# A change to a kernel

A Trainium2 kernel in raw Bass. Each change is traced through the code before it is run; then its result is given, and at the end why.

## The inputs

From the reference program:

~~~python
D_MODEL = 1024
BATCH = 1
SEQ = 256
DEPTH = 2
CHUNK = 64
Q_BLOCK = 128
EPS = 1e-6
A_HEADS = 8
A_HEAD_DIM = 64
A_WIDTH = A_HEADS * A_HEAD_DIM
KV_LATENT = 128
IDX_HEADS = 8
IDX_DIM = 64
TOPK_MAX = 256
B_WIDTH = D_MODEL - A_WIDTH
B_GROUPS = 4
B_GROUP_DIM = B_WIDTH // B_GROUPS
SGU_CHUNK = 128
POOL_WINDOWS = (2, 4, 8, 16)
C_GROUPS = len(POOL_WINDOWS)
C_GROUP_DIM = D_MODEL // C_GROUPS
N_GROUPS = 4
EXPERTS_PER_GROUP = 8
N_EXPERTS = N_GROUPS * EXPERTS_PER_GROUP
TOP_K_IN_GROUP = 2
D_EXPERT = 256
IN_SIZES = (A_WIDTH, KV_LATENT, IDX_HEADS * IDX_DIM, IDX_DIM, IDX_HEADS, B_WIDTH, B_WIDTH)
D_IN = sum(IN_SIZES)
IN_OFFSETS = tuple(int(o) for o in np.cumsum(IN_SIZES)[:-1])
N_EVEN = (DEPTH + 1) // 2
N_ODD = DEPTH // 2
kernel_name = "hybrid_dsa_sgu_pool_hmoe_trunk"
_drawn_inputs = setup_inputs
def setup_inputs(seed: int = 0) -> dict:
    key = jax.random.key(seed)
    ks = iter(jax.random.split(key, 32))
    f32 = jnp.float32
    D = D_MODEL
    def nrm(shape, scale):
        return jax.random.normal(next(ks), shape, f32) * scale
    def gain(shape):
        return 1.0 + 0.02 * jax.random.normal(next(ks), shape, f32)
    return {
        "x": nrm((BATCH, SEQ, D), 1.0),
        "c": nrm((BATCH, D), 1.0),
        "w_mod": nrm((DEPTH, D, 6 * D), 0.5 * D ** -0.5),
        "b_mod": nrm((DEPTH, 6 * D), 0.02),
        "norm_mix": gain((DEPTH, D)),
        "norm_ffn": gain((DEPTH, D)),
        "w_in": nrm((N_EVEN, D, D_IN), D ** -0.5),
        "kv_norm": gain((N_EVEN, KV_LATENT)),
        "w_kv_up": nrm((N_EVEN, KV_LATENT, 2 * A_HEAD_DIM), KV_LATENT ** -0.5),
        "sgu_norm": gain((N_EVEN, B_WIDTH)),
        "w_s": nrm((N_EVEN, B_GROUPS, SGU_CHUNK, SGU_CHUNK), SGU_CHUNK ** -0.5),
        "b_s": gain((N_EVEN, B_GROUPS, SGU_CHUNK)),
        "w_o": nrm((N_EVEN, D, D), D ** -0.5),
        "w_pool": nrm((N_ODD, C_GROUPS, C_GROUP_DIM, C_GROUP_DIM), C_GROUP_DIM ** -0.5),
        "pool_scale": gain((N_ODD, D)),
        "w_gr": nrm((DEPTH, D, N_GROUPS), D ** -0.5),
        "b_gr": nrm((DEPTH, N_GROUPS), 0.01),
        "w_er": nrm((DEPTH, D, N_EXPERTS), D ** -0.5),
        "b_er": nrm((DEPTH, N_EXPERTS), 0.01),
        "w_gate": nrm((DEPTH, N_EXPERTS, D, D_EXPERT), D ** -0.5),
        "w_up": nrm((DEPTH, N_EXPERTS, D, D_EXPERT), D ** -0.5),
        "w_down": nrm((DEPTH, N_EXPERTS, D_EXPERT, D), D_EXPERT ** -0.5),
        "norm_out": gain((D,)),
    }
def setup_inputs(seed=0):
    import zlib
    import numpy as np
    out = dict(_drawn_inputs(seed))
    spreads = {}
    factors = {'norm_mix': 3.066,
     'norm_ffn': 4.151,
     'kv_norm': 8.0,
     'sgu_norm': 8.0,
     'b_s': 7.337,
     'pool_scale': 5.902,
     'b_gr': 5.43,
     'b_er': 6.461,
     'norm_out': 2.812}
    for name, (base, spread) in spreads.items():
        noise = np.random.default_rng([zlib.crc32(name.encode()), seed]).standard_normal(out[name].shape)
        drawn = base * np.exp(spread * noise) if base else spread * noise
        out[name] = __import__('jax').numpy.asarray(drawn.astype(out[name].dtype))
    for name, factor in factors.items():
        out[name] = (out[name] * factor).astype(out[name].dtype)
    return out
~~~

## The kernel

This version passes the check below. Parts that the changes do not touch are left out, as marked.

~~~python
from contextlib import ExitStack
import concourse.bass as bass
from concourse import mybir
F32 = mybir.dt.float32
F32R = mybir.dt.float32r
I32 = mybir.dt.int32
ALU = mybir.AluOpType
ACT = mybir.ActivationFunctionType
AX = mybir.AxisListType.X
P = 128
EPS = 1e-6
CHUNK = 64
# ... lines 13 to 16 left out
def trunk(nc, x, c, w_mod, b_mod, norm_mix, norm_ffn, w_in, kv_norm, w_kv_up, sgu_norm, w_s, b_s, w_o,
          w_pool, pool_scale, w_gr, b_gr, w_er, b_er, w_gate, w_up, w_down, norm_out, out):
    T, D = x.shape[1:]
    L, NE, _, FE = w_gate.shape
# ... lines 21 to 25 left out
    HALF = 512
# ... lines 27 to 35 left out
    with ExitStack() as ctx:
# ... lines 37 to 41 left out
        XS = 4
        ring = sb("ring", [P, CH * KT * HALF])
        dn_w = sb("dn_w", [P, 2, FT, D])
        UT = 2
        UN = KT // UT
        parts = sb("parts", [P, 2, 2, UT, HALF], F32R)
# ... lines 48 to 51 left out
        gates = sb("gates", [P, 4, D])
# ... lines 53 to 55 left out
        before = sb("before", [P, P])
        slot_no = sb("slot_no", [P, SLOTS])
        rows = sb("rows", [9, D])
# ... lines 59 to 83 left out
        def gu_at(s):
            return ring[:, s * KT * HALF:(s + 1) * KT * HALF].rearrange("p (w k f) -> p w k f", w=2, k=KT)
# ... lines 86 to 107 left out
        xn_parts = parts[:].rearrange("p b h k n -> p (b h k n)").rearrange("p (h t d) -> p h t d", h=2, t=TT)
# ... lines 109 to 117 left out
        act_s = hflat[:, 1024:1536].rearrange("p (b t f) -> p b t f", b=2, t=FT)
        actT = hflat[:, 1536:1792].rearrange("p (b t s) -> p b t s", b=2, t=FT)
        PAD = 16
        hp, sA, sB = ar(0, 2176, k=8), ar(2176, 2176, k=8), ar(4352, 2176, k=8)
        wpool = dn_w[:, 0].rearrange("p t d -> p (t d)").rearrange("p (g t n) -> p g t n", g=4, t=2)
        def v3(a, n):
            return rt[:, a:a + TT * n].rearrange("p (t n) -> p t n", t=TT)
        rt_gd, rt_ge, rt_dd, rt_q, rt_m = rt[:, 74:82], rt[:, 82:90], rt[:, 260:262], rt[:, 262:264], rt[:, 110:112]
# ... lines 126 to 134 stand in the diff
        def arrivals(n):
            return 16 * sum(chunk_dmas[i] for i in range(n % CH, n + 1, CH))
# ... lines 137 to 143 stand in the diff
        names = """c_in x_in early_in small_in late_in consts c_tanh csb_ready
            chunk_done acc_dve scaled acc_pool xn_part1 xn_part2 wpool_in mod_kept col_done col_kept ab_ready
            square_sum mean_sq inv_rms xn_ready xT_done hT_act hT_dve x_ready
            ws_turned wsT_copied wsT_ready gain_row gain_ready
            qi_done qi_kept kv_sq kv_ms kv_inv wkv_ready kv_ready kt_turned kiT_ready kvnT_ready
            kup_done kup_kept q_done q_kept v_done v_kept v_poly v_tanh ln_ms ln_inv vln_ready
            u_done u_kept u_poly u_tanh u_ready score_done score_relu score_added
            att_done att_shift att_exp att_ready p_turned pT_ready pv_done cat_act cat_dve
            mix_done sgu_done bT_ready
            lg_done g_shift e_group e_pair_in e_pair asg_ready tot_done tot_ready off_done
            sel_ready comb_ready xg_done xg_act xg_dve win_ready comb_turned combT_ready
            row_done pool_ready y_turned ysl_act ysl_dve out_ready out_stored dve_own pool_own""".split()
        S = {n: sem(n) for n in names}
        chunk_in = [sem(f"chunk_in{i}") for i in range(CH)]
        gu_in = [[sem(f"gu_in{l}_{i}") for i in range(XS)] for l in range(L)]
        dn_in = [[sem(f"dn_in{l}_{i}") for i in range(2)] for l in range(L)]
        E = [{n: sem(f"{n}{l}") for n in ("xw_part1", "xw_ready", "part1_ready", "parts_ready", "unit_done", "part2_kept",
                                          "gu_ready", "gu_tanh", "gl_ready", "act_ready", "act_turned", "actT_ready",
                                          "down_done", "y_act", "y_dve", "y_last_act", "y_last_dve")} for l in range(L)]
        def head_at(place):
            return 2 * (place % (H // 2)) + place // (H // 2)
        def xslot(j):
            return (FIRST + j) % XS
        EARLY, SMALL, LATE = 4, 14, 4 * L
        block = ctx.enter_context(nc.Block())
        @block.sync
        def _(sp):
            sp.dma_start(cs[:, 0, :], c.rearrange("b (p k) -> p (b k)", p=P)).then_inc(S["c_in"], 16)
            for t in range(TT):
                sp.dma_start(x_res[:, t, :], x[0, t * P:(t + 1) * P, :]).then_inc(S["x_in"], 16)
            win_in = w_in[0].rearrange("(p k) n -> p k n", k=KT)
            def chunk(n):
                kind, what = plan[n]
                dst, arrived = chunk_at(n), chunk_in[n % CH]
                if kind == "mod":
                    l, v = mods[what // 2]
                    a = v * D + (what % 2) * HALF
                    sp.dma_start(dst, w_mod[l].rearrange("(p k) n -> p k n", k=KT)[:, :, a:a + HALF]).then_inc(arrived, 16)
                elif kind == "out":
                    sp.dma_start(dst, w_o[0].rearrange("(k p) n -> p k n", p=P)[:, :, what * HALF:(what + 1) * HALF]
                                 ).then_inc(arrived, 16)
                elif what == "kv":
                    sp.dma_start(dst[:, :, 0:LAT], win_in[:, :, KV0:KV0 + LAT]).then_inc(arrived, 16)
                    sp.dma_start(dst[:, :, LAT:LAT + 72], win_in[:, :, KI0:KI0 + 72]).then_inc(arrived, 16)
                else:
                    a = {"qi": QI0, "q": Q0, "v": V0, "u": U0}[what]
                    sp.dma_start(dst, win_in[:, :, a:a + HALF]).then_inc(arrived, 16)
            for n in range(FIRST):
# ... lines 192 to 194 left out
            def gate_up(l, s, e):
                for w, src in enumerate((w_gate, w_up)):
                    sp.dma_start(gu_at(s)[:, w], src[l][bass.ds(e, 1)].rearrange("o (p k) f -> p (o k) f", k=KT)
                                 ).then_inc(gu_in[l][s], 16)
            def down(l, b, e):
                sp.dma_start(dn_w[:, b], w_down[l][bass.ds(e, 1)].rearrange("o (p t) d -> p (o t) d", t=FT)
                             ).then_inc(dn_in[l][b], 16)
            def expert_at(j):
                return sp.value_load(eid_i[0:1, bass.ds(j, 1)], min_val=0, max_val=NE - 1)
            for l in range(L):
                for j in range(XS):
                    sp.wait_ge(S["chunk_done"], (FIRST, len(plan))[l] - CH + 1 + j)
                    gate_up(l, xslot(j), j)
                    if l == 1 and j == 2:
                        sp.wait_ge(S["mix_done"], 10)
                    if j >= 2:
                        down(l, j % 2, j - 2)
                sp.wait_ge(S["win_ready"], l + 1)
                groups = sp.value_load(grp_i[0:1, l:l + 1], min_val=0, max_val=(PASSES - 1) * NE // XS) + NE // XS
                with sp.Fori(1, groups) as i:
                    for b in range(XS):
                        e = expert_at(i * XS + b)
                        sp.wait_ge(E[l]["parts_ready"], i * (XS * UN) + UN * (b + 1 - XS))
                        gate_up(l, xslot(b), e)
                        e = expert_at(i * XS + (b - 2))
                        sp.wait_ge(E[l]["down_done"], i * XS + (b - 3))
                        down(l, b % 2, e)
                sp.wait_ge(E[l]["down_done"], groups * XS - 3)
                down(l, 0, NE - 2)
                sp.wait_ge(E[l]["down_done"], groups * XS - 2)
                down(l, 1, NE - 1)
                if l == 0:
                    for n in range(FIRST, len(plan)):
                        if n < FIRST + XS:
                            sp.wait_ge(E[l]["parts_ready"], groups * (XS * UN) + UN * (n - FIRST + 1 - XS))
# ... lines 230 to 232 left out
                        if n == FIRST + 1:
# ... lines 234 to 240 left out
        def _(pool):
# ... lines 242 to 256 left out
            for n, (dst, src) in enumerate(((bias_col[:, 0], b_mod[0].rearrange("(v p k) -> p v k", v=6, k=KT)),
# ... lines 258 to 260 left out
                             (rows[0:1], b_mod[0:1, 2 * D:3 * D]), (rows[1:2], b_mod[0:1, 5 * D:6 * D]),
                             (rows[2:3], b_mod[1:2, 2 * D:3 * D]), (rows[3:4], b_mod[1:2, 5 * D:6 * D]),
                             (rows[4:5], pool_scale[0:1]), (rows[5:6], norm_out.rearrange("(o d) -> o d", o=1)),
                             (rows[6:7], norm_mix[1:2]), (rows[7:9], b_mod[1, 0:2 * D].rearrange("(v d) -> v d", v=2)),
# ... lines 265 to 270 left out
                pool.dma_start(dst, src, allow_slow_non_contiguous=True).then_inc(S["early_in" if n < EARLY else "small_in"], 16)
                if n == EARLY - 1:
                    power(0)
            for l in range(L):
                for dst, src in ((wroute[:, l, :, 0:NG], w_gr[l].rearrange("(p k) n -> p k n", k=KT)),
# ... lines 276 to 278 left out
                    pool.dma_start(dst, src).then_inc(S["late_in"], 16)
# ... lines 280 to 297 left out
            def add_up(ms):
                for m in ms:
                    w = chunk_at(chunk_no["mod", m])
                    pool.wait_ge(S["scaled"], BY_POOL.index(m) + 1)
                    done(pool.tensor_tensor(w[:, 0:4, :], w[:, 0:4, :], w[:, 4:8, :], ALU.add))
                    done(pool.tensor_tensor(w[:, 0:2, :], w[:, 0:2, :], w[:, 2:4, :], ALU.add))
                    pool.tensor_tensor(w[:, 0, :], w[:, 0, :], w[:, 1, :], ALU.add).then_inc(S["acc_pool"], 1)
            def split_tokens(l):
                pool.wait_ge(S["xn_part1"], l + 1)
                for t in range(TT):
                    ins = pool.tensor_tensor(xn_parts[:, 1, t], xn[:, t, :], xn_parts[:, 0, t].bitcast(F32), ALU.subtract)
                ins.then_inc(S["xn_part2"], 1)
            def gates_by_slot(l):
                pool.wait_ge(S["sel_ready"], l + 1)
                for t in range(TT):
                    pool.tensor_scalar(comb2[:, t, :], slot_no[:], slot2[:, t:t + 1], gate2[:, t:t + 1], ALU.is_equal, ALU.mult)
                    done(pool.tensor_scalar(comb[:, t, :], slot_no[:], slot1[:, t:t + 1], gate1[:, t:t + 1], ALU.is_equal, ALU.mult))
                    ins = pool.tensor_tensor(comb[:, t, :], comb[:, t, :], comb2[:, t, :], ALU.add)
                ins.then_inc(S["comb_ready"], 1)
# ... lines 317 to 329 stand in the diff
        def _(pe):
            def arrived(key):
                n = chunk_no[key]
                pe.wait_ge(chunk_in[n % CH], arrivals(n))
                return chunk_at(n)
            def turned(src, t, k, natural):
                return src[:, t, k * P:(k + 1) * P] if natural else src[:, t, :].rearrange("p (q k) -> p k q", k=KT)[:, k]
# ... lines 337 to 345 stand in the diff
                    pe.wait_ge(S["pT_ready"], 6)
                wide = vec in GATE
                o = bank[m % 2][:, :] if wide else bank[m % 2][0:1, :]
                if vec in ROW_BIAS:
                    r = ROW_BIAS[vec]
                    pe.matmul(o, row_sel[:, r, :] if wide else ident[0:9, r:r + 1],
                              rows[:, half * HALF:(half + 1) * HALF], start=True, stop=False)
                for k in range(on_pe(m)):
                    pe.matmul(o, csb[:, k, :] if wide else cs[:, 2, k:k + 1], w[:, k, :],
                              start=(k == 0 and vec not in ROW_BIAS), stop=False)
                if m in BY_POOL:
                    pe.wait_ge(S["acc_pool"], BY_POOL.index(m) + 1)
                else:
                    pe.wait_ge(S["acc_dve"], by_dve.index(m) + 1)
                ins = pe.matmul(o, ones[:] if wide else ones[:, 0:1], w[:, 0 if m in BY_POOL else KT - 1, :],
                                start=(on_pe(m) == 0 and vec not in ROW_BIAS), stop=True)
# ... lines 362 to 370 stand in the diff
                waiting = None
                for m in ms:
                    mod_chunk(m)
                    if waiting is not None:
                        column(waiting)
                        waiting = None
                    if m % 2 and mods[m // 2] in columns:
                        waiting = columns.index(mods[m // 2])
                if waiting is not None:
                    column(waiting)
            def turn(n, natural=False):
                pe.wait_ge(S["xn_ready"], n + 1)
                for kk in range(4):
                    for k in (2 * kk, 2 * kk + 1):
                        for t in range(TT):
                            a = (k % 2) * T + t * P
                            ins = pe.transpose(bank[2 + kk][:, a:a + P], turned(xn, t, k, natural), ident[:])
# ... lines 388 to 403 left out
            mod_run(range(0, 4))
            hT_ready(1)
            by_channel(("in", "qi"), (6, 7), S["qi_done"])
            w = arrived(("in", "kv"))
# ... lines 408 to 414 left out
            mod_run(range(4, 6))
# ... lines 416 to 436 left out
            head_units(qiT, kiT, (3, 4, 6), S["score_done"], S["score_relu"])
            for g in range(4):
                ins = pe.transpose(bank[7][:, g * P:(g + 1) * P], ws_raw[:, g, :], ident[:])
            ins.then_inc(S["ws_turned"], 1)
            for k in range(KT):
                ins = pe.matmul(bank[2][:, k:k + 1], rows[:, k * P:(k + 1) * P], ident[0:9, 6:7], start=True, stop=True)
            ins.then_inc(S["gain_row"], 1)
# ... lines 444 to 450 stand in the diff
                for k in range(KT):
# ... lines 452 to 457 stand in the diff
            for t in range(TT):
                ins = pe.matmul(bank[2][:, T + t * P:T + (t + 1) * P], kvnT[:, t * P:(t + 1) * P], wkv[:, 2, :],
                                start=True, stop=True)
            ins.then_inc(S["kup_done"], 1)
            pe.wait_ge(S["score_relu"], 6)
            pe.wait_ge(S["q_kept"], 1)
            by_channel(("in", "u"), (6, 5), S["u_done"])
            mod_run(range(8, 10))
# ... lines 466 to 477 left out
            def turn_p(v):
# ... lines 479 to 482 left out
                for i in range(4):
                    src = att0[:, 4 * v + i, :] if v < 2 else att1[:, 2 * (v - 2) + i % 2, (i // 2) * P:(i // 2 + 1) * P]
                    ins = pe.transpose(b[:, i * P:(i + 1) * P], src, ident[:])
# ... lines 486 to 492 left out
            pe.wait_ge(S["mod_kept"], 10)
# ... lines 494 to 515 left out
            def route(l):
                mod_run((range(10, 12), range(18, 21))[l])
                turn(2 * l + 1)
                if l == 1:
                    mod_run(range(21, 22))
# ... lines 521 to 537 left out
                pe.matmul(b[:, 192:192 + NE], tot[0:NE, :], before[0:NE, 0:NE], start=True, stop=True).then_inc(S["off_done"], 1)
                pe.wait_ge(S["sel_ready"], l + 1)
                pe.wait_ge(S["xn_part2"], l + 1)
                for k in range(KT):
                    if k >= 4:
                        pe.wait_ge(S["xg_dve" if k % 2 else "xg_act"], 4 * l + (k - 4) // 2 + 1)
                    for t in range(TT):
                        for part in range(2):
# ... lines 546 to 552 stand in the diff
                def unit(j, b, u):
                    if u == 0:
                        pe.wait_ge(e["xw_ready"], j + 1)
                        if not isinstance(j, int) or j >= 2:
                            pe.wait_ge(e["gu_ready"], j - 1)
                    pe.wait_ge(e["parts_ready"], j * UN + (u + 1))
                    for i in range(UT):
                        k = UT * u + i
                        for part in range(2):
                            ins = pe.matmul(bank[b % 2][:, :], xw[:, b % 2, k].rearrange("p h s -> p (h s)"), parts[:, u % 2, part, i, :],
# ... lines 563 to 569 left out
                def down(j, b, loaded, quarter):
                    if quarter == 0:
                        pe.wait_ge(dn_in[l][b % 2], loaded)
# ... lines 573 to 583 left out
                def group(i):
                    for b in range(XS):
                        j = i * XS + b
                        last = i * XS + (b - 1), (b - 1) % XS
                        loaded = i * (8 * XS) + 16 * ((b - 1) // 2 + 1)
                        first = isinstance(i, int) and j == 0
                        unit(j, b, 0)
                        unit(j, b, 1)
                        if not first:
                            turn_act(*last)
                        unit(j, b, 2)
                        if not first:
                            down(*last, loaded, 0)
                            down(*last, loaded, 1)
                        unit(j, b, 3)
                        if not first:
                            down(*last, loaded, 2)
# ... lines 601 to 607 stand in the diff
                turn_act(groups * XS - 1, XS - 1)
                for quarter in range(4):
                    down(groups * XS - 1, XS - 1, groups * (8 * XS), quarter)
# ... lines 611 to 617 stand in the diff
                    for t in range(TT):
                        a = (s % 2) * T + t * P
                        ins = pe.transpose(bank[6 + s // 2][:, a:a + P], comb[:, t, s * P:(s + 1) * P], ident[:])
                    if s % 2:
                        ins.then_inc(S["comb_turned"], 1)
                for s in range(4):
                    for half in range(2):
                        if s >= 2:
# ... lines 626 to 642 left out
            mod_run(range(12, 14))
            combine(0)
            mod_run(range(14, 16))
            turn(2, natural=True)
            mod_run(range(16, 18))
# ... lines 648 to 658 left out
            for half in range(2):
                ins = pe.matmul(bank[2 + half][:, :], row_sel[:, 4, :], rows[:, half * HALF:(half + 1) * HALF],
# ... lines 661 to 665 left out
            for half in range(2):
                ins = pe.matmul(bank[2 + half][:, :], row_sel[:, 5, :], rows[:, half * HALF:(half + 1) * HALF],
                                start=True, stop=True)
            ins.then_inc(S["row_done"], 1)
        @block.scalar
        def _(act):
            def mod_run(ms):
                for m in ms:
                    vec, half = mods[m // 2], m % 2
                    act.wait_ge(S["chunk_done"], chunk_no["mod", m] + 1)
                    at = slice(half * HALF, (half + 1) * HALF)
# ... lines 677 to 683 stand in the diff
                            act.copy(raw_col[:, v, :], bank[1][:, 0:KT]).then_inc(S["col_kept"], 1)
            def scale(ms):
                for m in ms:
                    n = chunk_no["mod", m]
                    act.wait_ge(chunk_in[n % CH], arrivals(n))
                    for k in range(KT):
                        w = chunk_at(n)[:, k, :]
                        ins = act.activation(w, w, ACT.Identity, scale=cs[:, 2, k:k + 1])
# ... lines 692 to 709 left out
            mod_run(range(0, 4))
            modulated(0, 0, 0, hT)
            flat = lambda v: v.rearrange("p a b -> p (a b)")
            for i, ready in enumerate((S["qi_done"], None)):
                if ready is not None:
                    act.wait_ge(ready, 1)
                else:
                    act.wait_ge(S["chunk_done"], chunk_no["in", "qi"] + 1)
                act.copy(flat(qiT[:, 2 * i:2 * i + 2, :]), bank[6 + i][:, :]).then_inc(S["qi_kept"], 1)
            act.wait_ge(S["chunk_done"], chunk_no["in", "kv"] + 1)
# ... lines 720 to 722 left out
            mod_run(range(4, 6))
            act.wait_ge(S["early_in"], 16 * EARLY)
            for w in range(2):
                for i in range(2):
                    ins = act.copy(wkv[:, 1 + w, i * HD:(i + 1) * HD], wkv[:, 0, w * HD:(w + 1) * HD])
# ... lines 728 to 731 left out
                    act.wait_ge(S["score_added"], u - 1)
                act.activation(relu[:, u % 2, :], bank[(3, 4, 6)[u % 3]][:, :], ACT.Relu, scale=HD ** -0.5
                               ).then_inc(S["score_relu"], 1)
            act.wait_ge(S["ws_turned"], 1)
            act.copy(flat(wsT), bank[7][:, :]).then_inc(S["wsT_copied"], 1)
            for i, b in enumerate((5, 7)):
                if i == 0:
                    act.wait_ge(S["q_done"], 1)
# ... lines 740 to 746 stand in the diff
                else:
# ... lines 748 to 753 stand in the diff
            act.activation(flat(gtmp), flat(gtmp), ACT.Tanh, scale=GELU_C).then_inc(S["v_tanh"], 1)
            act.wait_ge(S["ws_turned"], 1)
            act.wait_ge(S["score_done"], 6)
            for i, b in enumerate((6, 5)):
                if i == 0:
                    act.wait_ge(S["u_done"], 1)
                else:
                    act.wait_ge(S["chunk_done"], chunk_no["in", "u"] + 1)
                act.copy(flat(uT[:, 2 * i:2 * i + 2, :]), bank[b][:, :])
                act.activation(flat(usq[:, 2 * i:2 * i + 2, :]), bank[b][:, :], ACT.Square).then_inc(S["u_kept"], 1)
            mod_run(range(8, 10))
# ... lines 765 to 773 left out
            def keep_p(v):
# ... lines 775 to 780 left out
                if v < 2:
                    act.copy(pT0[:, v * 512:(v + 1) * 512], b[:, :]).then_inc(S["pT_ready"], 1)
                else:
                    a = 2 * (v - 2) * P
                    act.copy(pT1[:, :, a:a + 2 * P], b[:, :].rearrange("p (s q) -> p s q", s=2)).then_inc(S["pT_ready"], 1)
            def keep_heads(t):
                act.wait_ge(S["pv_done"], 2 * t + 1)
                act.copy(catT[0:HD, 0:4, t * P:(t + 1) * P], bank[3][0:HD, :].rearrange("p (k q) -> p k q", k=4)
# ... lines 789 to 791 left out
            scale((10, 11))
            def route(l):
                mod_run((range(10, 12), range(18, 19))[l])
                squares(2 * l + 1)
                if l == 1:
                    mod_run(range(19, 22))
                modulated(2 * l + 1, l, 2, hT)
# ... lines 799 to 805 stand in the diff
                act.wait_ge(S["e_pair_in"], l + 1)
                act.activation(rt_q, rt_dd, ACT.Exp).then_inc(S["e_pair"], 1)
                for k in range(0, KT, 2):
# ... lines 809 to 815 stand in the diff
                def window(j, b):
                    start = act.value_load(win_i[0:1, bass.ds(j, 1)], min_val=0, max_val=SLOTS)
                    if not isinstance(j, int) or j >= 2:
                        act.wait_ge(e["unit_done"], j * UN - UN)
                    act.copy(xw[:, b % 2, :, 0, :], xgT[:, :, bass.ds(start, WIN)]).then_inc(e["xw_part1"], 1)
                def first_parts(j, b, u, loaded):
                    if u == 0:
                        act.wait_ge(gu_in[l][xslot(b)], loaded)
                    if not isinstance(j, int) or j * UN + u >= 2:
                        act.wait_ge(e["unit_done"], j * UN + (u - 1))
                    act.copy(parts[:, u % 2, 0].rearrange("p k (w f) -> p w k f", w=2), gu_at(xslot(b))[:, :, UT * u:UT * u + UT, :]
                             ).then_inc(e["part1_ready"], 1)
                def keep_part2(j, b):
                    act.wait_ge(e["unit_done"], j * UN + UN)
                    if not isinstance(j, int) or j >= 2:
                        act.wait_ge(e["gu_ready"], j - 1)
                    act.copy(part2[:, b % 2, :], bank[b % 2][WIN:2 * WIN, :]).then_inc(e["part2_kept"], 1)
                def tanh(j, b):
                    act.wait_ge(e["gu_ready"], j + 1)
                    if not isinstance(j, int) or j >= 2:
                        act.wait_ge(e["act_ready"], j - 1)
                    act.activation(th[:, b % 2, :], gu[:, b % 2, 0:FE], ACT.Tanh, scale=0.5).then_inc(e["gu_tanh"], 1)
                def keep_act(j, b):
# ... lines 839 to 841 left out
                    act.copy(actT[:, b % 2], bank[2 + b % 2][:, 0:FT * P].rearrange("p (t s) -> p t s", t=FT)[:, :, 0:WIN]).then_inc(e["actT_ready"], 1)
                def keep_y(j, b, signal):
# ... lines 844 to 847 left out
                    act.copy(yT[:, 0:4, bass.ds(start, WIN)], bank[4 + 2 * (b % 2)][:, 0:4 * WIN].rearrange("p (k s) -> p k s", k=4)
                             ).then_inc(signal, 1)
                def group(i):
                    for b in range(XS):
                        j, loaded = i * XS + b, i * 32 + 32
# ... lines 853 to 855 left out
                        first_parts(j, b, 0, loaded)
                        if n >= 1:
                            keep_part2(*last)
                        first_parts(j, b, 1, loaded)
                        if n >= 1:
                            tanh(*last)
                        first_parts(j, b, 2, loaded)
                        if n >= 1:
                            keep_act(*last)
                        first_parts(j, b, 3, loaded)
# ... lines 866 to 879 left out
            def combine(l):
                for i in range(2):
                    act.wait_ge(S["comb_turned"], 2 * l + i + 1)
                    act.copy(flat(combT[:, 2 * i:2 * i + 2, :]), bank[6 + i][:, :]).then_inc(S["combT_ready"], 1)
                for s in range(4):
                    act.wait_ge(S["y_turned"], 8 * l + 2 * s + 1)
                    act.copy(ysl[:, s, 0:HALF], bank[2 * (s % 2)][:, :]).then_inc(S["ysl_act"], 1)
            route(0)
            experts(0)
            mod_run(range(12, 14))
# ... lines 890 to 892 left out
            mod_run(range(14, 16))
            modulated(2, 1, 0, hp[:, :, PAD:PAD + T])
            scale((18,))
            mod_run(range(16, 18))
# ... lines 897 to 902 left out
        def _(dve):
# ... lines 904 to 909 left out
            tt, ts, stt = dve.tensor_tensor, dve.tensor_scalar, dve.scalar_tensor_tensor
# ... lines 911 to 918 left out
            def scale_shift(n, l, which):
                sh, sc = (l, which // 2 * 3), (l, which // 2 * 3 + 1)
                dve.wait_ge(S["col_kept"], columns.index(sc) + 1)
                a, s = raw_col[:, columns.index(sc), :], raw_col[:, columns.index(sh), :]
# ... lines 923 to 925 left out
                else:
                    done(tt(ab[:, l, which + 1, :], s, bias_col[:, l, sh[1], :], ALU.add))
                    done(stt(ab[:, l, which, :], a, 1.0, bias_col[:, l, sc[1], :], ALU.add, ALU.add))
                g = {(0, 0): 0, (0, 2): 1, (1, 2): 2, (1, 0): 3}[l, which]
                tt(ab[:, l, which, :], ab[:, l, which, :], gain_col[:, g, :], ALU.mult).then_inc(S["ab_ready"], 1)
# ... lines 931 to 936 left out
            def residual(gate, parts, tmp):
                for n, (t, half, b, ready, value) in enumerate(parts):
                    dve.wait_ge(ready, value)
                    at = slice(half * HALF, (half + 1) * HALF)
                    y = tmp[:, (n % 2) * HALF:(n % 2 + 1) * HALF]
                    done(tt(y, bank[b][:, :], gates[:, gate, at], ALU.mult))
                    ins = tt(x_res[:, t, at], x_res[:, t, at], y, ALU.add)
# ... lines 944 to 947 left out
            def add_up(ms):
                for m in ms:
                    n = chunk_no["mod", m]
                    dve.wait_ge(chunk_in[n % CH], arrivals(n))
                    w = chunk_at(n)
                    done(ts(w[:, KT - 1, :], w[:, KT - 1, :], cs[:, 2, KT - 1:KT], None, ALU.mult))
                    for k in range(on_pe(m), KT - 1):
                        ins = stt(w[:, KT - 1, :], w[:, k, :], cs[:, 2, k:k + 1], w[:, KT - 1, :], ALU.mult, ALU.add)
                        if k < KT - 2:
                            done(ins)
                    ins.then_inc(S["acc_dve"], 1)
# ... lines 959 to 961 left out
            dve.tensor_copy(csb, cs[:, 2, :].unsqueeze(2).to_broadcast([P, KT, P])).then_inc(S["csb_ready"], 1)
            normed(0)
            add_up(range(0, 4))
# ... lines 965 to 967 left out
            add_up(range(4, 6))
            dve.wait_ge(S["kv_sq"], 1)
            ts(stat[:, 8:10], stat[:, 6:8], 1.0 / LAT, EPS, ALU.mult, ALU.add).then_inc(S["kv_ms"], 1)
            for t in range(TT):
                a = t * 200 + LAT
                dve.tensor_copy(kidup[:, t, :].rearrange("p (r d) -> p r d", r=2),
                                bank[2][:, a:a + HD].unsqueeze(1).to_broadcast([P, 2, HD]))
# ... lines 975 to 1000 left out
            def gelu_poly(sq, v, after):
                done(ts(sq, sq, GELU_A, 1.0, ALU.mult, ALU.add))
                tt(sq, sq, v, ALU.mult).then_inc(after, 1)
# ... lines 1004 to 1012 left out
            add_up(range(6, 8))
# ... lines 1014 to 1021 left out
            add_up(range(8, 10))
# ... lines 1023 to 1031 left out
            for t in range(TT):
                ins = ts(vtk[:, t, :], vtk[:, t, :], rt[:, 680 + 2 * t:681 + 2 * t], stat[:, 18 + t:19 + t],
                         ALU.subtract, ALU.mult)
# ... lines 1035 to 1037 left out
            def shift(u):
# ... lines 1039 to 1042 left out
                for i, (h, a) in enumerate(zip(heads, views)):
# ... lines 1044 to 1069 left out
            for g in range(4):
                src = bank[3 + g // 2][:, (g % 2) * T:(g % 2 + 1) * T].rearrange("p (n i) -> p n i", n=2)
                ins = stt(catT[:, 4 + g, :].rearrange("p (n i) -> p n i", n=2), src, sgug[:, g:g + 1],
                          bsb[:, g, :].unsqueeze(1).to_broadcast([P, 2, P]), ALU.mult, ALU.add)
# ... lines 1074 to 1080 left out
            def first_max(oh, src, mx, eq, n):
                done(dve.tensor_reduce(mx, src, AX, ALU.max))
                wide = mx.unsqueeze(2).to_broadcast([P, TT, n])
                done(tt(eq, src, wide, ALU.is_equal))
                done(tt(eq, eq, rank[:, 8 - n:8].unsqueeze(1).to_broadcast([P, TT, n]), ALU.mult))
                done(dve.tensor_reduce(rt_m, eq, AX, ALU.max))
                done(tt(oh, eq, rt_m.unsqueeze(2).to_broadcast([P, TT, n]), ALU.is_equal))
            def route(l):
                if l == 1:
                    add_up((20,))
                normed(2 * l + 1)
                if l == 1:
                    add_up((21,))
# ... lines 1094 to 1098 left out
                for t in range(TT):
                    ins = tt(lg[:, t, :], bank[6][:, t * 64:t * 64 + RCOLS], broute[:, l, :], ALU.add)
# ... lines 1101 to 1103 left out
                tt(v3(74, NG), lg[:, :, 0:NG], gmax.unsqueeze(2).to_broadcast([P, TT, NG]), ALU.subtract).then_inc(S["g_shift"], 1)
                el = rt[:, 112:176].rearrange("p (t g e) -> p t g e", t=TT, g=NG)
                for t in range(TT):
                    ins = tt(el[:, t], lg[:, t, NG:RCOLS].rearrange("p (g e) -> p g e", g=NG),
                             ohg[:, t, :].unsqueeze(2).to_broadcast([P, NG, EG]), ALU.mult)
# ... lines 1109 to 1115 left out
                tt(rt_dd, m2, m1, ALU.subtract).then_inc(S["e_pair_in"], 1)
                for oh, a in ((oh1, asg1), (oh2, asg2)):
                    for t in range(TT):
                        ins = tt(a[:, t].rearrange("p (g e) -> p g e", g=NG), ohg[:, t, :].unsqueeze(2).to_broadcast([P, NG, EG]),
                                 oh[:, t, :].unsqueeze(1).to_broadcast([P, NG, EG]), ALU.mult)
                done(ins)
                tt(asg[:], asg1, asg2, ALU.add).then_inc(S["asg_ready"], 1)
# ... lines 1123 to 1129 left out
                done(tt(g1, pg, rt[:, 264:266], ALU.mult))
                done(tt(g2, g1, rt_q, ALU.mult))
# ... lines 1132 to 1138 left out
                done(tt(pos, bank[7][:, 0:2 * NE].rearrange("p (t e) -> p t e", t=TT),
                        off.unsqueeze(1).to_broadcast([P, TT, NE]), ALU.add))
                slot = [slot1, slot2]
                for n, a in enumerate((asg1, asg2)):
                    done(tt(a, a, pos, ALU.mult))
# ... lines 1144 to 1164 left out
                       ALU.mult, ALU.add).then_inc(S["xg_dve"], 1)
            def experts(l):
                e = E[l]
                def window(j, b):
                    start = dve.value_load(win_i[0:1, bass.ds(j, 1)], min_val=0, max_val=SLOTS)
                    dve.wait_ge(e["xw_part1"], j + 1)
                    tt(xw[:, b % 2, :, 1, :], xgT[:, :, bass.ds(start, WIN)], xw[:, b % 2, :, 0, :].bitcast(F32), ALU.subtract
                       ).then_inc(e["xw_ready"], 1)
                def second_parts(j, b, u):
                    dve.wait_ge(e["part1_ready"], j * UN + (u + 1))
                    first, second = (parts[:, u % 2, h].rearrange("p k (w f) -> p w k f", w=2) for h in range(2))
                    tt(second, gu_at(xslot(b))[:, :, UT * u:UT * u + UT, :], first.bitcast(F32), ALU.subtract
                       ).then_inc(e["parts_ready"], 1)
                def add_parts(j, b):
                    dve.wait_ge(e["part2_kept"], j + 1)
                    if not isinstance(j, int) or j >= 2:
                        dve.wait_ge(e["act_ready"], j - 1)
                    tt(gu[:, b % 2, :], bank[b % 2][0:WIN, :], part2[:, b % 2, :], ALU.add).then_inc(e["gu_ready"], 1)
                def silu_mul(j, b):
                    dve.wait_ge(e["gu_tanh"], j + 1)
                    dve.wait_ge(e["gu_ready"], j + 1)
                    g, u = gu[:, b % 2, 0:FE], gu[:, b % 2, FE:2 * FE]
                    stt(gl[:, b % 2, :], th[:, b % 2, :], 1.0, g, ALU.add, ALU.mult).then_inc(e["gl_ready"], 1)
# ... lines 1188 to 1227 left out
            def combine(l):
# ... lines 1229 to 1231 left out
                if l == 0:
                    add_up(range(14, 16))
# ... lines 1234 to 1237 left out
            add_up(range(12, 14))
# ... lines 1239 to 1248 left out
            src, dst = hp, sA
            for g in range(4):
                step, win = 2 ** g, 2 ** (g + 1)
                done(tt(dst[:, 2 * g:KT, PAD:PAD + T], src[:, 2 * g:KT, PAD:PAD + T],
                        src[:, 2 * g:KT, PAD - step:PAD + T - step], ALU.add))
                y, h = dst[:, 2 * g:2 * g + 2, PAD:PAD + T], hp[:, 2 * g:2 * g + 2, PAD:PAD + T]
                done(stt(hT[:, 2 * g:2 * g + 2, win - 1:T], y[:, :, win - 1:T], 1.0 / win, h[:, :, win - 1:T], ALU.mult, ALU.subtract))
                for i in range(2):
                    done(tt(y[:, i, 0:win - 1], y[:, i, 0:win - 1], edge[:, 0:win - 1], ALU.mult))
# ... lines 1258 to 1264 stand in the diff
                ins = tt(gates[:, 2, at], gates[:, 2, at], bank[2 + half][:, :], ALU.mult)
            done(ins)
            residual(2, [(i % 2, i // 2, 4 + i, S["mix_done"], 6 + i + 1) for i in range(4)], ar(8192, 1024))
            route(1)
            experts(1)
            combine(1)
            normed(4, write=False)
            dve.wait_ge(S["row_done"], 2)
            for t in range(TT):
                for half in range(2):
                    at = slice(half * HALF, (half + 1) * HALF)
                    ins = stt(xn[:, t, at], x_res[:, t, at], stat[:, 4 + t:5 + t], bank[2 + half][:, :], ALU.mult, ALU.mult)
# ... lines 1277 to 1279 left out
def kernel(**inputs):
# ... lines 1281 to 1285 left out
    for name in INPUTS:
        a = np.ascontiguousarray(inputs[name])
        arrays[f"in_{name}"] = a
        args.append(nc.dram_tensor(f"in_{name}", a.shape, mybir.dt.from_np(a.dtype), kind="ExternalInput").ap())
    out = nc.dram_tensor("out_0", inputs["x"].shape, F32, kind="ExternalOutput").ap()
# ... lines 1291 to 1293 left out
~~~

## The check

Each version is built for the chip and then run in the instruction-level simulator with its race detector on. The run must end, and the outputs must be finite and agree with the reference within bounds. A version can fail by a data race, a semaphore race, a deadlock, NaN or inf, wrong values, a read of memory that it has not written, or a refusal by the build. The simulator fills memory that was never written with NaN and refuses most reads of bytes that still belong to an earlier tile.

## Change 1, to the kernel above

~~~diff
--- before.py
+++ after.py
@@ -126,9 +126,10 @@
         asg1, asg2, asg, tot = v3(270, NE), v3(334, NE), v3(398, NE), rt[:, 526:526 + P]
         bank = [ctx.enter_context(nc.psum_tensor(f"bank{i}", [P, 512], F32)) for i in range(8)]
         mods = [(l, v) for l in range(L) for v in range(6)]
-        plan = [("mod", m) for m in range(4)] + [("in", "qi"), ("in", "kv"), ("mod", 4), ("mod", 5), ("in", "q"), ("mod", 6),
-                ("mod", 7), ("in", "v"), ("in", "u"), ("mod", 8), ("mod", 9), ("out", 0), ("out", 1)]
-        plan += [("mod", m) for m in range(10, 24)]
+        plan = [("mod", m) for m in range(4)] + [("in", "qi"), ("in", "kv"), ("mod", 4), ("mod", 5), ("in", "q"), ("in", "v"),
+                ("mod", 6), ("mod", 7), ("in", "u"), ("mod", 8), ("mod", 9), ("out", 0), ("out", 1)]
+        plan += [("mod", m) for m in (10, 11, 22, 23, *range(12, 22))]
+        turn_of = {m: i for i, m in enumerate(m for kind, m in plan if kind == "mod")}
         FIRST = plan.index(("mod", 12))
         chunk_no = {key: n for n, key in enumerate(plan)}
         chunk_dmas = [2 if key == ("in", "kv") else 1 for key in plan]
@@ -137,7 +138,9 @@
         GATE = {(0, 2): 0, (0, 5): 1, (1, 2): 2, (1, 5): 3}
         def on_pe(m):
             return 3 if m < 4 or 12 <= m < 16 else 5 if m in (20, 21) else 0
-        BY_POOL = [10, 11, 16, 17, 18, 19, 22, 23]
+        def row_at(m):
+            return gates[0:1, 3, :] if m < 12 else rows[0:1, :]
+        BY_POOL = [10, 11, 22, 23, 16, 17, 18, 19]
         by_dve = [m for m in range(24) if m not in BY_POOL]
         columns = [v for v in mods if v not in GATE]
         ROW_BIAS = {(0, 2): 0, (0, 5): 1, (1, 2): 2, (1, 5): 3, (1, 0): 7, (1, 1): 8}
@@ -317,13 +320,13 @@
             add_up((10, 11))
             power(1)
             split_tokens(0)
+            add_up((22, 23))
             gates_by_slot(0)
             add_up((16, 17))
             power(2)
             add_up((18, 19))
             power(3)
             split_tokens(1)
-            add_up((22, 23))
             gates_by_slot(1)
             power(4)
         @block.tensor
@@ -337,9 +340,10 @@
             def mod_chunk(m):
                 vec, half = mods[m // 2], m % 2
                 w = arrived(("mod", m))
-                if m >= 2:
-                    pe.wait_ge(S["mod_kept"], m - 1)
-                    before_it = mods[(m - 2) // 2]
+                i = turn_of[m]
+                if i >= 2:
+                    pe.wait_ge(S["mod_kept"], i - 1)
+                    before_it = next(mods[x // 2] for x in turn_of if turn_of[x] == i - 2)
                     if m % 2 and before_it in columns:
                         pe.wait_ge(S["col_kept"], columns.index(before_it) + 1)
                 if m == 11:
@@ -362,9 +366,9 @@
                 ins.then_inc(S["chunk_done"], 1)
             def column(v):
                 vec = columns[v]
-                pe.wait_ge(S["mod_kept"], 2 * mods.index(vec) + 2)
+                pe.wait_ge(S["mod_kept"], turn_of[2 * mods.index(vec) + 1] + 1)
                 for k in range(KT):
-                    src = turned(gates[0:1, 3:4, :], 0, k, natural=vec in ((1, 0), (1, 1)))
+                    src = turned(row_at(2 * mods.index(vec)).unsqueeze(1), 0, k, natural=vec in ((1, 0), (1, 1)))
                     ins = pe.matmul(bank[1][:, k:k + 1], src, ones[0:1, 0:1], start=True, stop=True)
                 ins.then_inc(S["col_done"], 1)
             def mod_run(ms):
@@ -444,7 +448,6 @@
             pe.wait_ge(S["kvnT_ready"], 1)
             pe.wait_ge(S["wsT_copied"], 1)
             by_channel(("in", "q"), (5, 7), S["q_done"])
-            mod_run(range(6, 8))
             pe.wait_ge(S["score_relu"], 5)
             w = arrived(("in", "v"))
             for t in range(TT):
@@ -452,6 +455,7 @@
                     ins = pe.matmul(bank[3 + t][:, :], hT[:, k, t * P:(t + 1) * P], w[:, k, :],
                                     start=(k == 0), stop=(k == KT - 1))
                 ins.then_inc(S["v_done"] if t == 0 else S["chunk_done"], 1)
+            mod_run(range(6, 8))
             pe.wait_ge(S["gain_ready"], 1)
             pe.wait_ge(S["wkv_ready"], 1)
             pe.matmul(bank[2][:, 0:T], wkv[:, 1, :], kvnT, start=True, stop=True)
@@ -546,7 +550,7 @@
                             ins = pe.matmul(bank[2 + k % 4][:, :], turned(xn_parts[:, part], t, k, False), sel[:, t, :],
                                             start=(t == 0 and part == 0), stop=(t == TT - 1 and part == 1))
                     ins.then_inc(S["xg_done"], 1)
-                if l == 1:
+                if l == 0:
                     mod_run(range(22, 24))
             def experts(l):
                 e = E[l]
@@ -601,7 +605,7 @@
                             down(*last, loaded, 3)
                 pe.wait_ge(S["win_ready"], l + 1)
                 groups = pe.value_load(grp_i[0:1, l:l + 1], min_val=0, max_val=(PASSES - 1) * NE // XS) + NE // XS
-                pe.wait_ge(S["mod_kept"], 12 * (l + 1))
+                pe.wait_ge(S["mod_kept"], (14, 24)[l])
                 group(0)
                 with pe.Fori(1, groups) as i:
                     group(i)
@@ -611,7 +615,7 @@
             def combine(l):
                 pe.wait_ge(E[l]["y_last_act"], 1)
                 pe.wait_ge(E[l]["y_last_dve"], 1)
-                pe.wait_ge(S["mod_kept"], 14 if l == 0 else 24)
+                pe.wait_ge(S["mod_kept"], (16, 24)[l])
                 pe.wait_ge(S["col_kept"], 5 if l == 0 else 8)
                 pe.wait_ge(S["comb_ready"], l + 1)
                 for s in range(4):
@@ -677,7 +681,7 @@
                     if vec in GATE:
                         act.copy(gates[:, GATE[vec], at], bank[m % 2][:, :]).then_inc(S["mod_kept"], 1)
                     else:
-                        act.copy(gates[0:1, 3, at], bank[m % 2][0:1, :]).then_inc(S["mod_kept"], 1)
+                        act.copy(row_at(m)[:, at], bank[m % 2][0:1, :]).then_inc(S["mod_kept"], 1)
                         if half:
                             v = columns.index(vec)
                             act.wait_ge(S["col_done"], v + 1)
@@ -740,7 +744,6 @@
                 else:
                     act.wait_ge(S["chunk_done"], chunk_no["in", "q"] + 1)
                 act.copy(flat(qT[:, 2 * i:2 * i + 2, :]), bank[b][:, :]).then_inc(S["q_kept"], 1)
-            mod_run(range(6, 8))
             for t in range(TT):
                 if t == 0:
                     act.wait_ge(S["v_done"], 1)
@@ -748,6 +751,7 @@
                     act.wait_ge(S["chunk_done"], chunk_no["in", "v"] + 1)
                 act.copy(vtk[:, t, :], bank[3 + t][:, :])
                 act.activation(gtmp[:, t, :], bank[3 + t][:, :], ACT.Square).then_inc(S["v_kept"], 1)
+            mod_run(range(6, 8))
             act.wait_ge(S["kup_done"], 1)
             act.copy(arena[:, 11008:11520], bank[2][:, :]).then_inc(S["kup_kept"], 1)
             act.wait_ge(S["v_poly"], 1)
@@ -799,7 +803,7 @@
                 for t in range(TT):
                     ins = act.copy(xn_parts[:, 0, t], xn[:, t, :])
                 ins.then_inc(S["xn_part1"], 1)
-                if l == 1:
+                if l == 0:
                     scale((22, 23))
                 act.wait_ge(S["g_shift"], l + 1)
                 act.activation(rt_ge, rt_gd, ACT.Exp).then_inc(S["e_group"], 1)
@@ -809,7 +813,7 @@
                     act.wait_ge(S["xg_done"], KT * l + k + 1)
                     act.activation(xgT[:, k, 0:SLOTS], bank[2 + k % 4][:, :], ACT.Identity,
                                    scale=ab[:, l, 2, k:k + 1], bias=ab[:, l, 3, k:k + 1]).then_inc(S["xg_act"], 1)
-                if l == 1:
+                if l == 0:
                     mod_run(range(22, 24))
             def experts(l):
                 e = E[l]
@@ -1258,7 +1262,7 @@
                 tt(hT[:, 2 * g:2 * g + 2, 0:win - 1], y[:, :, 0:win - 1], h[:, :, 0:win - 1], ALU.subtract
                    ).then_inc(S["pool_ready"], 1)
                 src, dst = dst, (sB if g % 2 == 0 else sA)
-            dve.wait_ge(S["mod_kept"], 18)
+            dve.wait_ge(S["mod_kept"], turn_of[17] + 1)
             dve.wait_ge(S["row_done"], 1)
             for half in range(2):
                 at = slice(half * HALF, (half + 1) * HALF)
~~~

### Trace

1. Hunks in order.
- `plan`: `("in","v")` moves ahead of mods 6 and 7. The tail becomes 10, 11, 22, 23, 12..21. `turn_of` is new. `FIRST`, `chunk_no` and ring slots follow.
- `row_at`: a scratch row in `gates[0:1,3]` for m<12, else `rows[0:1]`. `BY_POOL` is reordered.
- Pool: `add_up((22, 23))` moves after `split_tokens(0)`.
- PE `mod_chunk` and `column`: `mod_kept` counts now go through `turn_of`, and the row source through `row_at`.
- PE: `mod_run(range(6, 8))` moves behind v (banks 0, 1). `mod_run(range(22, 24))` moves to `l == 0`.
- PE `experts` and `combine`: `mod_kept` constants (14, 24) and (16, 24).
- ACT: the row copy goes to `row_at(m)`; mods 6/7 run after v; `scale((22, 23))` and the run of 22/23 move to `l == 0`.
- DVE: `mod_kept` wait `turn_of[17] + 1`.

2. Chunk numbers. Entries before the tail: 4 mods, qi, kv, 4, 5, q, v, 6, 7, u, 8, 9, out0, out1 = 17 (0..16). The tail is 10→17, 11→18, 22→19, 23→20, 12→21, ..., 18→27, 19→28, 20→29, 21→30. `len(plan)` = 31. `FIRST` was 19 and is now 21. PE finishes chunks in this order: q, v, 6, 7, u, 8, 9, out, 10, 11, 22, 23, then 12..21. The `chunk_done` counts therefore agree with `chunk_no`.

3. `turn_of`: 0..11 unchanged, 22→12, 23→13, 12→14, ..., 17→19, 21→23. For m=22, i=12, the wait is `mod_kept` 11, so mod 10 has left bank 0. For m=12, i=14, the wait is 13, so mod 22 has left bank 0. For m=15, i=17, the predecessor is mod 13 with vector (1,0), a column, so the `col_kept` wait applies. Parity keeps banks alternating. Experts(0) needs 14 kept (0..11, 22, 23); combine(0) comes after 12 and 13, giving 16; DVE needs 17 kept, count 20. These close.

4. Does the scratch row in `rows[0:1]` collide with the bias matmuls, which read all nine rows? Mod 12 is read at half 0 by PE, then ACT writes `rows[0, 0:512]` after its `chunk_done`. Mod 13's bias reads columns 512:1024, which are disjoint. Mod 14 reads 0:512 but first waits until mod 12 is kept; 15 waits for 13; 16 and 17 wait for 14 and 15. The `row_sel[:, 4, :]` matmuls come after mod 17, which waited for 15. Mod 18's ACT write waits for a `chunk_done` issued later on PE than those matmuls, and matmuls complete in program order. The last `row_sel[:, 5, :]` reads follow `mod_kept` 24. Bias row 0 itself is needed only by mods 4 and 5, and selectors elsewhere multiply the finite scratch row by 0. Closed.

5. Could a column read be overwritten? ACT at `half` waits `col_done` `v + 1` before its next copy, so mod 14 or 20 cannot overwrite the row early. `gates[:, 3, :]` receives 22/23 after mod 9's `col_done`, and later rows use `rows[0:1]`. `row_at(...).unsqueeze(1)` gives [1,1,D], which `turned(..., 0, k, ...)` indexes properly. Closed.

6. Pool and ACT for 22/23: ACT scales after `xn_part1`, Pool waits `BY_POOL.index(22) + 1` = 3 and 4, after 10 and 11. `add_up` precedes `gates_by_slot(0)`, and PE reaches mod 22 only after its `sel_ready` wait, on which `add_up` does not depend. There is no cycle in printed lines. Chunk 20 reuses the slot of chunk 16 (out 1), whose consumption needs neither 22 nor 23.

7. Moving mods 6/7 behind v: v writes banks 3 and 4 and mods use 0 and 1. ACT keeps v first, then 6/7, then waits `kup_done`, which matches PE's order. DVE's exact lines around `add_up(range(6, 8))` are left out; before the change mods 6/7 were due before v, so DVE already supplied them without v, and later demand adds no cycle.

8. `FIRST` also sets the expert slots: `return (FIRST + j) % XS`, XS = 4. Is this still aligned with the mod chunks? CH is defined in left-out lines, but the printed ones tie it: chunk n from `FIRST` to `FIRST + XS - 1` refills after `parts_ready` for expert slot `n - FIRST`, and the layer waits use `- CH + 1 + j` against slot `(FIRST + j) % XS`. Both require chunk slots to cycle mod 4, so CH = 4. (CH = 8 would take 128 KiB for the ring alone, besides the other large buffers, and `gu_at` indexes the same slots.)

9. Layer 0: j=0 goes to slot 21 % 4 = 1, last held by chunk 17. The wait is `chunk_done` ≥ 21 − 4 + 1 = 18, so chunk 17 is consumed. j=1: slot 2, chunk 18, wait 19. j=2: slot 3, chunk 19, wait 20. j=3: slot 0, chunk 20, wait 21. Correct. The refill at n=21 uses slot 1 = xslot(0), also correct.

10. Layer 1: the base count is `len(plan)` = 31. Waits for j=0..3 are 28, 29, 30, 31, which release the slots of chunks 27, 28, 29, 30: slots 3, 0, 1, 2. Destinations are xslot = 1, 2, 3, 0. With the old `FIRST` = 19 the slots were 3, 0, 1, 2, because 19 and 31 are equal mod 4. With 21 they are off by two.
- j=0: after `chunk_done` ≥ 28 (mod 18 finished), `gate_up` writes ring slot 1, which holds chunk 29, mod 20.
- j=1: after ≥ 29, it writes slot 2, which holds chunk 30, mod 21.

11. Does something else delay these DMAs? The printed SP wait on `mix_done` 10 stands only at j == 2, after both writes have been issued. At `chunk_done` = 28 PE still has mods 19 and 20 in `mod_run(range(18, 21))`; mod 20 reads `w[:, k, :]` for k 0..4 and 7. Mod 21 is read still later, after `turn(3)`, and DVE's `add_up((21,))` reads and writes slot 2. The only wait ahead of each new write concerns an older chunk. The Trainium skill's DMA page states that two DMAs on one queue are not ordered in completion, so SP's order does not even separate chunk 29's load from the new write. Nothing orders the expert DMA with PE's reads of mod 20, nor with DVE's and PE's accesses to mod 21.

12. Weighing: all counts of `mod_kept`, `scaled` and `chunk_done` and the new scratch row close. The slot rotation does not: layer 1's first two gate/up loads are released two chunks early for their slots. Unordered access exists on every schedule, and a race detector should report it. Wrong modulation columns for layer 1 would only be the later symptom. The forecast is a data race in `ring` slots 1 and 2.

Verdict before the run: it fails with a data race (chance of passing: 4 in 100).

### Result

The version failed with a data race.

~~~text
RaceCondition: Single-core race (core 0)
WRITE(ring) without proper synchronization with prior op WRITE(ring) that updates chunk_in1 to 144, but this WRITE only waited on chunk_in1 >= 128. Both are SDMA packets (numbered per (queue, engine) ring, over the whole run, in the order their producers registered them): prior is packets on HWDGE queue of SP (qSPDynamicHW) engines 0,1,2,3,4,5,6,7,8,9,10,11,12,13,14,15 (#130 on engine 0); current is packets on HWDGE queue of SP (qSPDynamicHW) engines 0,1,2,3,4,5,6,7,8,9,10,11,12,13,14,15 (#132 on engine 0): same ring (engine 0), but no packet from #130 up to (not including) #132 carries DMB or [cut]
Prior Instruction I-338 :  SP DMACopy wait:S[chunk_done]>=26 out=[dt.float32@ring_set+4096:[[16384, 128], [512, 8], [1, 512]]] in=[dt.float32@in_w_mod_set+6295552:[[6144, 1024], [1, 1], [1, 512]]] queue=qSPDynamicHW mode=Copy oob_is_err=True cce_op=AluOpType.bypass single_packet=False ant_dge_precooked=False  update:S[chunk_in1]+=16
Current Instruction I-342 :  SP DMACopy wait:S[chunk_done]>=28 out=[dt.float32@ring_set+4096:[[16384, 128], [1, 2048]]] in=[dt.float32@in_w_gate_set+8388608:[[2048, 128], [1, 2048]]] queue=qSPDynamicHW mode=Copy oob_is_err=True cce_op=AluOpType.bypass single_packet=False ant_dge_precooked=True  update:S[gu_in1_1]+=16
~~~

## Trying a fix

Steps 10 and 11 found it. I-338 loads chunk 29 into ring slot 1, which brings `chunk_in1` to 144; I-342, layer 1's first `gate_up`, writes that slot after `chunk_done` 28 only. The wait must name the last chunk in `xslot(j)`: 30, 31, 28, 29. Remapping the slots would touch three engines.

~~~diff
--- before.py
+++ after.py
@@ -207,5 +207,6 @@
             for l in range(L):
                 for j in range(XS):
-                    sp.wait_ge(S["chunk_done"], (FIRST, len(plan))[l] - CH + 1 + j)
+                    base = (FIRST, len(plan))[l]
+                    sp.wait_ge(S["chunk_done"], base - CH + 1 + (xslot(j) - base) % XS)
                     gate_up(l, xslot(j), j)
                     if l == 1 and j == 2:
~~~

Layer 0 keeps its waits 18 to 21. Layer 1 waits for 30, 31, 28, 29, so slots 1, 2, 3, 0 are free of chunks 29, 30, 27, 28. Mods 20 and 21 need none of the expert loads that SP now holds back, so no cycle appears. The reuse of bank 1 after mod 21's column is ordered through `ab_ready` and the routing. Left-out lines may still hide a second fault, but a pass is likely. Chance of passing: 86 in 100.

The patched version passed the check.

The run confirms that releasing each slot by its own last chunk cures the fault; it was not run on a chip. The remap of the rows, the moved mods and the new `plan` stay, but no run tested any one of them by itself. SP runs in order, so layer 1's loads at j = 2 and 3 issue behind the wait for 31, though 28 and 29 suffice for their slots; at j = 3 the wait was 31 before the patch too. The forecast's bank 1 order through `ab_ready` rests partly on left-out lines.

## Why change 1 failed

The rule comes from the code: a layer's first gate/up load into a ring slot may be issued only after the slot's last chunk is finished, which the code checks by `chunk_done`; the later loads wait for `parts_ready`. Before the change `FIRST` = 19 and `len(plan)` = 31 were congruent mod 4, so one slot map served both layers' waits; no other printed wait protected layer 1.

A chip would be exposed too: no printed wait holds the expert load until PE has read mod 20, and the Trainium skill's page on DMA says that DMAs on one queue are not ordered in completion.

The trace in hindsight. The forecast was right. Step 10 decided it, and step 11 found no later wait and named chunk 29's load against the new write, the pair that the message reports. Step 8 inferred CH = 4 although its definition is left out; the message's ring row of 16384 elements, 4 × 8 × 512, confirms it. Step 7 rested on left-out DVE lines, and step 6 on printed lines only for its absence of a cycle. The failing run stopped before its outputs were compared; the patched version keeps PE's new order, the `turn_of` counts and the scratch row, so they pass the check there. The second collision named, slot 2 with chunk 30, is not in the message; the patched version's wait for 31 closes it.

To carry over. When a reordered load plan shifts the start index of a ring shared by two phases, recompute for every layer both the slot written and the slot that the wait releases. Two bases may have agreed only modulo the ring size.
